# A change to a kernel

A Trainium2 kernel in raw Bass. Each change is traced through the code before it is run; then its result is given, and at the end why.

## The inputs

From the reference program:

~~~python
D_MODEL = 1024
BATCH = 1
SEQ = 256
DEPTH = 2
CHUNK = 64
N_EVEN = (DEPTH + 1) // 2
N_ODD = DEPTH // 2
POOL_WINDOWS = (2, 4, 8, 16)
N_POOL_GROUPS = 4
POOL_WIDTH = D_MODEL // 2
POOL_GROUP = POOL_WIDTH // N_POOL_GROUPS
SB_HEAD_DIM = 64
SB_HEADS = (D_MODEL // 2) // SB_HEAD_DIM
SB_WIDTH = SB_HEADS * SB_HEAD_DIM
SB_BLOCK = 128
IN_WIDTH = POOL_WIDTH + 3 * SB_WIDTH
MIX_WIDTH = POOL_WIDTH + SB_WIDTH
RW_HEAD = 64
RW_HEADS = D_MODEL // RW_HEAD
W_LORA = 64
A_LORA = 64
G_LORA = 160
GN_EPS = 64e-5
N_EXPERTS = 64
TOP_K = 8
N_GROUPS = 8
TOPK_GROUPS = 4
EXPERT_FF = 256
SHARED_FF = 256
ROUTED_SCALE = 2.5
MOE_BLOCK = 128
DN_ALPHA = (2.0 * DEPTH) ** 0.25
DN_BETA = (8.0 * DEPTH) ** -0.25
LN_EPS = 1e-5
kernel_name = 'hybrid_pool_stickbreak_rwkv7_moe'
~~~

The reference program's inputs, by name, type and shape:

~~~text
x: float32 [1, 256, 1024]
ln_mix_g: float32 [2, 1024]
ln_mix_b: float32 [2, 1024]
ln_ffn_g: float32 [2, 1024]
ln_ffn_b: float32 [2, 1024]
ab_w_in: float32 [1, 1024, 2048]
ab_pool_w: float32 [1, 4, 128, 128]
ab_pool_scale: float32 [1, 512]
ab_w_out: float32 [1, 1024, 1024]
rw_mu: float32 [1, 6, 1024]
rw_w_r: float32 [1, 1024, 1024]
rw_w_k: float32 [1, 1024, 1024]
rw_w_v: float32 [1, 1024, 1024]
rw_w_w1: float32 [1, 1024, 64]
rw_w_w2: float32 [1, 64, 1024]
rw_w0: float32 [1, 1024]
rw_a1: float32 [1, 1024, 64]
rw_a2: float32 [1, 64, 1024]
rw_a0: float32 [1, 1024]
rw_g1: float32 [1, 1024, 160]
rw_g2: float32 [1, 160, 1024]
rw_k_k: float32 [1, 1024]
rw_k_a: float32 [1, 1024]
rw_r_k: float32 [1, 16, 64]
rw_lnx_g: float32 [1, 1024]
rw_lnx_b: float32 [1, 1024]
rw_w_o: float32 [1, 1024, 1024]
moe_w_router: float32 [2, 1024, 64]
moe_e_bias: float32 [2, 64]
moe_w_gate: float32 [2, 64, 1024, 256]
moe_w_up: float32 [2, 64, 1024, 256]
moe_w_down: float32 [2, 64, 256, 1024]
moe_ws_gate: float32 [2, 1024, 256]
moe_ws_up: float32 [2, 1024, 256]
moe_ws_down: float32 [2, 256, 1024]
~~~

## The kernel

This version passes the check below. Parts that the changes do not touch are left out, as marked.

~~~python
import math
from contextlib import ExitStack
import numpy as np
import concourse.bass as bass
from concourse import mybir
P = 128
D = 1024
T = 256
TT = T // P
KT = D // P
E = 64
FF = 256
# ... lines 13 to 17 left out
CAP = 48
NR = -(-T // CAP) - 1
NOV = 2 * -(-T * 8 // (2 * CAP))
PAIRS = E // 2
OCTS = E // 8
EX = 4
# ... lines 24 to 29 stand in the diff
GN_EPS = 64e-5
CDEC = math.exp(-0.5)
BIG = 1.0e30
LEVELS = 5
CB = 256
F32 = mybir.dt.float32
# ... lines 36 to 48 left out
    def sync(self):
        self.eng.wait_ge(self.sem, self.base + self.n)
    def enter(self, i, first, per):
        self.start, self.per = self.base + self.n, per
# ... lines 53 to 56 left out
def program(nc, a):
    ctx = ExitStack()
    with ctx:
        def sb(name, shape, dt=F32):
            return ctx.enter_context(nc.sbuf_tensor(name, shape, dt))
        def sem(name):
            return ctx.enter_context(nc.semaphore(name))
        X = sb("X", [P, TT, D])
        xT = sb("xT", [P, KT, T])
        GB = sb("GB", [P, 2, D])
        RING = sb("RING", [P, 3, 6144])
        WR = sb("WR", [P, 2, KT, E])
        EB = sb("EB", [P, 2, E])
        ident = sb("ident", [P, P])
        identh = sb("identh", [P, P // 2])
        identb = identh[:, :].bitcast(BF16)
        ones = sb("ones", [P, P])
        before = sb("before", [P, P])
        bones = sb("bones", [P, P])
# ... lines 76 to 82 stand in the diff
        MU = sb("MU", [P, 6, KT])
        VEC = sb("VEC", [P, 8, KT])
        V_W0, V_A0, V_KK, V_KA, V_RK, V_LG, V_LB, V_1KA = range(8)
        thr = sb("thr", [P, NR])
        rbase = sb("rbase", [P, NR])
        iotap = sb("iotap", [P, NOV])
        ecol = sb("ecol", [P, 1])
        ioi = sb("ioi", [P, T + 1], I32)
        elist = sb("elist", [1, NOV], I32)
        stat = sb("stat", [P, 2, 6])
        mv = sb("mv", [P, TT, 5])
        LNT = sb("LNT", [P, 2, KT])
        cnti = sb("cnti", [1, 4], I32)
        AFL = 25300
        PS = ctx.enter_context(nc.psum_tensor("PS", [P, 8, 512], F32))
        AR_BASE = -(-nc.sbuf_base // 64) * 64
        AR = nc.alloc_sbuf_tensor_at("AR", [P, AFL], F32, offset=AR_BASE)
        def split_parts(name, at, *shape):
            return nc.alloc_sbuf_tensor_at(name, [P, *shape], F32R, offset=AR_BASE + 4 * at)
        class Area:
            def __init__(self, buf, at=0, end=None):
                self.buf, self.at, self.end = buf, at, end
            def __call__(self, *shape):
# ... lines 106 to 112 left out
                return v.rearrange(f"p ({' '.join(names)}) -> p {' '.join(names)}",
                                   **{c: s for c, s in zip(names, shape)})
# ... lines 115 to 130 left out
        am.at = -(-am.at // 16) * 16
# ... lines 132 to 183 left out
        LMT = AR[:, AFL - 9 * P:AFL].rearrange("p (l t) -> p l t", l=9)
# ... lines 185 to 193 left out
        PSC = a0b(4)
# ... lines 195 to 214 left out
        DCE = a1_(NCH, KT)
# ... lines 216 to 234 left out
        area_b = Area(flat, 6144, 18432)
        def take(*shape):
            n = int(np.prod(shape))
            return (area_a if area_a.at + n <= area_a.end else area_b)(*shape)
        half_rows = [slice(0, CH), slice(CH, P)]
# ... lines 240 to 247 stand in the diff
        GMB = [take(KT, 2, CH) for _ in range(NCH)]
        GMK = [take(KT, 2, CH) for _ in range(NCH)]
        UU = AT.rearrange("p k t -> p (k t)").rearrange("p (c k t) -> p c k t", c=NCH, k=KT)
        SS = KTT.rearrange("p k t -> p (k t)").rearrange("p (c k t) -> p c k t", c=NCH, k=KT)
        RES = xT[:, :, :].rearrange("p k t -> p (k t)").rearrange("p (t d) -> p t d", t=TT)
# ... lines 253 to 275 left out
        def copy_turned(eng, copy, st, n):
            eng.wait_ge(s_tr, 4 * st + n + 1)
            copy(xT[:, 4 * (n % 2):4 * (n % 2) + 4, P * (n // 2):P * (n // 2) + P],
# ... lines 279 to 293 left out
        def split_x(g, link, st, t):
# ... lines 295 to 298 left out
            nc.gpsimd.tensor_tensor(XL[:, t, :, :], by_chunk, XH[:, t, :, :], ALU.subtract).then_inc(moe_shared["x_split"], 1)
# ... lines 300 to 337 left out
        def gp_scaled(link, t, cols):
            link(nc.gpsimd.tensor_tensor(X[:, t, cols], X[:, t, cols], GB[:, 0, cols], ALU.mult))
            link.sync()
            nc.gpsimd.tensor_tensor(X[:, t, cols], X[:, t, cols], GB[:, 1, cols], ALU.add).then_inc(s_zg, 1)
        LAST_GP = (512, 256)
        def norm_last(v, link):
            v.wait_ge(s_gb, 32 * 4)
            for t in range(TT):
# ... lines 346 to 354 left out
                if LAST_GP[t] < 512:
                    cols = slice(LAST_GP[t], 512)
# ... lines 357 to 359 left out
                    nc.vector.tensor_tensor(X[:, t, cols], X[:, t, cols], GB[:, 1, cols], ALU.add).then_inc(s_zv, 1)
# ... lines 361 to 380 left out
        def load_ln(sp, st):
# ... lines 382 to 387 left out
            sp.dma_start(GB[:, 0, :], g[l:l + 1, :].to_broadcast([P, D])).then_inc(s_gb, 16)
            sp.dma_start(GB[:, 1, :], b[l:l + 1, :].to_broadcast([P, D])).then_inc(s_gb, 16)
# ... lines 390 to 466 left out
        def copy_tiles(s, dst, tile0, iters):
            with s.Fori(0, iters) as i:
                for n in range(4):
                    s.wait_ge(s_pj, 4 * i + (tile0 + n + 1))
                    nc.scalar.copy(dst[:, ds(4 * i + n, 1), :], PS[:, 4 + n:5 + n, 0:T]).then_inc(s_pe, 1)
        def constants(g):
# ... lines 473 to 491 left out
            keep(LMT[:, 7, :], [[1, P]], 0, -1, ALU.is_gt)
            keep(LMT[:, 8, :], [[1, P]], 0, -1, ALU.is_ge)
# ... lines 494 to 499 left out
            for c in range(NCH):
                link(nc.gpsimd.memset(m01[:, c * CH:c * CH + 1], 0.0))
            link(nc.gpsimd.memset(Z1[:, :, T:T + 1], 1.0))
            link.sync()
            for lv in range(LEVELS + 2):
                low = lv <= LEVELS
                w = 1 << (lv if low else 0)
                nb = P // (2 * w)
                v = LMT[:, lv, :].rearrange("p (n t) -> p n t", t=2 * w)
                lo, hi = v[:, :, 0:w], v[:, :, w:2 * w]
                link(nc.gpsimd.memset(hi if low else lo, 0.0))
                first = w if low else 0
                for pattern, base, mult in (([[-2 * w, nb], [0, w]], -first, 1),
                                            ([[2 * w, nb], [0, w]], first + w - 1, -1)):
                    keep(lo if low else hi, pattern, base, mult, ALU.is_ge)
                    link.sync()
            for rows in half_rows:
                link(nc.gpsimd.tensor_copy(E64[rows, :], ident[rows, rows]))
                link.sync()
# ... lines 519 to 529 stand in the diff
            link(nc.gpsimd.memset(iotab[:, CAP:B], 4.0 * T))
            link(nc.gpsimd.tensor_copy(iotab[:, 0:CAP], ioi[:, 0:CAP]))
            link(nc.gpsimd.tensor_copy(iotap[:, :], ioi[:, 0:NOV]))
            link(nc.gpsimd.tensor_copy(ecol[:, :], ioi[:, T:T + 1]))
            link(nc.gpsimd.tensor_scalar(thr[:, :], ioi[:, 1:NR + 1], float(CAP), None, ALU.mult))
            link(nc.gpsimd.tensor_scalar(rbase[:, :], ioi[:, 1:NR + 1], -float(CAP), 1.0, ALU.mult, ALU.add))
            link.sync()
            g.sem_inc(s_const, 1)
        L = []
# ... lines 539 to 553 left out
        def sp_mix0(sp):
# ... lines 555 to 562 left out
            sp.dma_start(EB[:, :, :].rearrange("p l e -> p (l e)"),
                         a["moe_e_bias"].rearrange("(o l) e -> o (l e)", o=1).to_broadcast([P, 2 * E])).then_inc(s_vec, 16)
# ... lines 565 to 582 left out
        def gp_mix0(g):
# ... lines 584 to 587 left out
            for lv, dst in enumerate([WS1, WS2, WS1, WS2]):
# ... lines 589 to 593 left out
                nc.gpsimd.tensor_tensor(DIF[:, lv, :], DIF[:, lv, :], UQK[:, lv, :], ALU.subtract).then_inc(s_dif, 1)
# ... lines 595 to 651 left out
        def act_mix0(s):
# ... lines 653 to 657 left out
            def turned(q):
                s.wait_ge(s_wt, q + 1)
                for n in range(4):
                    ins = nc.scalar.copy(WT[:, 4 * n:4 * n + 4, :], PS[:, 2 * q + n, :].rearrange("p (m q) -> p m q", m=4))
                ins.then_inc(s_wtc, 1)
# ... lines 663 to 667 left out
            nc.scalar.activation(FFT[:, :, 0:T], ZM[:, :, :], ACT.Sigmoid, scale=-1.0).then_inc(s_sig, 1)
            nc.scalar.activation(BET[:, :, :], ZM[:, :, :], ACT.Sigmoid).then_inc(s_sig, 1)
            for n in range(4):
                s.wait_ge(s_pj, 12 + n + 1)
                nc.scalar.copy(V0[:, n % 2, (n // 2) * CB:(n // 2) * CB + CB], PS[:, 4 + n, 0:CB]).then_inc(s_pe, 1)
            turned(0)
            s.wait_ge(s_yp, 1)
            for g in range(4):
                nc.scalar.activation(CAT[:, g, :], PS[:, 4 + g // 2, (g % 2) * T:(g % 2) * T + T], ACT.Copy,
                                     scale=PSC[:, g:g + 1]).then_inc(s_cat, 1)
# ... lines 678 to 680 left out
            nc.scalar.activation(FFT[:, :, 0:T], ZM[:, :, :], ACT.Sigmoid, scale=-1.0).then_inc(s_sig, 1)
# ... lines 682 to 684 left out
        def dve_mix0(v, link):
# ... lines 686 to 689 left out
            for q in range(TT):
# ... lines 691 to 693 left out
                for n in range(4):
                    nc.vector.scalar_tensor_tensor(
                        out=ZM[:, 2 * n:2 * n + 2, :], in0=PS[:, 4 * q + n, :].rearrange("p (h k) -> p h k", h=2),
                        scalar=HD ** -0.5, in1=MQ[:, q:q + 1, :].to_broadcast([P, 2, T]),
# ... lines 698 to 709 left out
        names = ["input_turned", "first_keys", "head_maps_ready", "keys_scaled", "head_squares_done",
# ... lines 711 to 713 left out
                 "gate_out", "gram_done", "gram_masked", "unit_ready", "turned", "turned_copied",
                 "residual_ready", "rhs_done", "rhs_ready", "solution_done", "solution_ready", "increment_done",
                 "state_ready", "y_done", "y_copied", "variance_ready", "deviation_ready", "normed_ready", "result_turned", "result_ready", "rhs_begun", "y_begun"]
        names += [n + str(w) for w in range(2) for n in ("seed_ready", "product_done", "factor_ready",
                                                         "inverse_done", "inverse_ready", "turned_inverse_done",
                                                         "turned_inverse_ready")]
        r = {n: sem("rwkv_" + n) for n in names}
        s_rw = [*s_wl, *s_wo]
        s_lg = sem("gate_weights_loaded")
        RW0 = (16 * 5, 16 * 5, 16, 16)
# ... lines 724 to 731 stand in the diff
        def masked_by(*grams):
            return max(masked_order.index(g) for g in grams) + 1
        def gram_bank(c, n):
            if n < 2:
                return (0, 4, 2, 6)[c] + n
            return (2, 6)[c % 2] + n % 2
        def token_rows(h, c):
            return half_rows[(c % 2) ^ h]
        def token_cols(h, c):
            q = 2 * (c // 2) + ((c % 2) ^ h)
            return slice(q * CH, (q + 1) * CH)
# ... lines 743 to 745 left out
        def sp_mix1(sp):
            sp.wait_ge(s_res, 4 * TT)
            for dst, src in [(w1, a["rw_w_w1"][0].rearrange("(p k) c -> p k c", k=KT)),
                             (a1w, a["rw_a1"][0].rearrange("(p k) c -> p k c", k=KT)),
                             (w2a2[0:64, :], a["rw_w_w2"][0]), (w2a2[64:128, :], a["rw_a2"][0])]:
                sp.dma_start(dst, src).then_inc(s_lw, 16)
            load_ln(sp, 2)
            for dst, src in [(g1, a["rw_g1"][0].rearrange("(p k) c -> p k c", k=KT)), (g2a, a["rw_g2"][0][0:P, :])]:
                sp.dma_start(dst, src).then_inc(s_lg, 16)
# ... lines 755 to 770 left out
            for dst, name in ((LG, "rw_lnx_g"), (LB, "rw_lnx_b")):
                sp.dma_start(dst, a[name][0:1, :].to_broadcast([P, D])).then_inc(r["norm_params_loaded"], 16)
            sp.wait_ge(r["y_done"], NCH)
# ... lines 774 to 778 left out
        def dve_mix1(v, link):
            V = nc.vector
# ... lines 781 to 831 left out
            V.tensor_scalar(SSQ, PS[:, 1, 0:T], 1e-24, None, ALU.max).then_inc(r["head_squares_guarded"], 1)
# ... lines 833 to 843 left out
            V.tensor_tensor(flat2(SG), flat2(T3), flat2(SG), ALU.subtract).then_inc(r["log_decay_ready"], 1)
            v.wait_ge(r["root_ready"], 1)
            V.reciprocal(SSQ, SSQ).then_inc(r["norm_ready"], 1)
            v.wait_ge(r["keys_scaled"], 1)
            V.tensor_tensor(flat2(KTT), flat2(KTT), flat2(T2), ALU.mult).then_inc(r["keys_mixed"], 1)
# ... lines 849 to 862 left out
            link(V.tensor_copy(by_tile[half_rows[0], :, :, :], ends[half_rows[0], :, :, :]))
            for par in range(2):
                link(V.tensor_copy(by_tile[half_rows[1], :, par, :], ends[half_rows[1], :, 1 - par, :]))
            link.sync()
            link(V.tensor_tensor(flat2(AT), flat2(AT), flat2(T3), ALU.mult))
# ... lines 868 to 870 left out
            for k in range(KT):
                ins = V.scalar_tensor_tensor(out=T1[:, k, :], in0=KTT[:, k, :], scalar=VEC[:, V_RK, k:k + 1],
# ... lines 873 to 875 left out
            link(V.tensor_tensor(flat2(RT), flat2(RT), flat2(T2), ALU.mult))
            link(V.tensor_tensor(flat2(KTT), flat2(KTT), flat2(T3), ALU.mult))
# ... lines 878 to 882 left out
        def dve_core(v, link):
            V = nc.vector
            wide = lambda m, n: m.rearrange("p (h o) -> p h o", o=1).to_broadcast([P, n, CH])
            bank = lambda b: PS[:, b, :].rearrange("p (k t) -> p k t", k=KT)
            mask = MKC[:, :, :].rearrange("p (o m) t -> p o (m t)", o=1).to_broadcast([P, 4, P])
            def masked(c, n):
                m, part = n // 2, n % 2
                v.wait_ge(r["gram_done"], gram_order.index((c // 2, n)) + 1)
                dst = (GMB, GMK)[m][c][:, 4 * part:4 * part + 4, :, :].rearrange("p k m t -> p k (m t)")
                V.tensor_tensor(dst, PS[:, gram_bank(c, n), :].rearrange("p (k f) -> p k f", k=4), mask,
                                ALU.mult).then_inc(r["gram_masked"], 1)
            def factor(c, lv):
# ... lines 895 to 904 stand in the diff
            def state(c):
                v.wait_ge(r["increment_done"], c + 1)
                dst, decay = SS[:, c + 1, :, :], wide(DCE[:, c, :], KT)
                if c == 0:
                    V.tensor_tensor(dst, bank(6), decay, ALU.mult).then_inc(r["state_ready"], 1)
                else:
                    link(V.tensor_tensor(dst, bank(6), SS[:, c, :, :], ALU.add))
                    link.sync()
                    V.tensor_tensor(dst, dst, decay, ALU.mult).then_inc(r["state_ready"], 1)
            def stats(t):
                v.wait_ge(r["y_copied"], 2 * t + 2)
                for h in range(16):
                    link(V.bn_stats(STS[:, t, h, :], YTK[:, t, h * HD:(h + 1) * HD]))
            def moments(t):
                link.sync()
                for h in range(16):
                    link(V.bn_aggr(MVS[:, t, h, :], STS[:, t, h, :]))
                link.sync()
                V.tensor_scalar(RS[:, t, :], MVS[:, t, :, 1], GN_EPS, None, ALU.add).then_inc(r["variance_ready"], 1)
            def normed(t):
                v.wait_ge(r["deviation_ready"], t + 1)
                link(V.reciprocal(RS[:, t, :], RS[:, t, :]))
                link.sync()
                v.wait_ge(r["residual_ready"], t + 1)
                for part in range(2):
                    heads = [(h, slice(h * HD, (h + 1) * HD)) for h in range(8 * part, 8 * part + 8)]
                    for h, cols in heads:
                        link(V.scalar_tensor_tensor(out=YTK[:, t, cols], in0=YTK[:, t, cols], scalar=MVS[:, t, h, 0:1],
                                                    in1=LG[:, cols], op0=ALU.subtract, op1=ALU.mult))
                    link.sync()
                    for h, cols in heads:
                        ins = V.scalar_tensor_tensor(out=YTK[:, t, cols], in0=YTK[:, t, cols], scalar=RS[:, t, h:h + 1],
                                                     in1=RES[:, t, cols], op0=ALU.mult, op1=ALU.add)
                    ins.then_inc(r["normed_ready"], 1)
            def gated(t):
                for c in range(2):
                    v.wait_ge(r["result_turned"], 2 * t + c + 1)
                    n = t * P + c * CH
                    V.tensor_tensor(KTT[:, :, n:n + CH], bank(4 + 2 * t + c), GTT[:, :, n:n + CH],
# ... lines 944 to 972 stand in the diff
            factor(2, 1)
            factor(3, 1)
            state(0)
            factor(2, 2)
            factor(3, 2)
            factor(2, 3)
            factor(3, 3)
            solution(1)
            state(1)
            factor(2, 4)
            factor(3, 4)
            factor(2, 5)
            factor(3, 5)
# ... lines 986 to 995 left out
        def act_mix1(s):
            A = nc.scalar
            flat2 = lambda m: m.rearrange("p k t -> p (k t)")
            for t in range(TT):
                act_normed(s, 1, t)
                s.wait_ge(s_tr, 4 * 2 + 2 * t + 2)
                for k in range(4, KT):
                    ins = A.activation(xT[:, k, t * P:(t + 1) * P], PS[:, 5 + 2 * t, (k - 4) * P:(k - 3) * P], ACT.Identity,
                                       scale=LNT[:, 0, k:k + 1], bias=LNT[:, 1, k:k + 1])
                ins.then_inc(r["input_turned"], 1)
            for t in range(TT):
                tile = slice(t * P, (t + 1) * P)
                for b in range(2):
# ... lines 1009 to 1013 left out
                    for n in range(4):
                        ins = A.activation(RT[:, 4 * b + n, tile], PS[:, 2 * t + b, n * P:(n + 1) * P], ACT.Square,
                                           scale=VEC[:, V_KK, 4 * b + n:4 * b + n + 1])
                    ins.then_inc(s_pe, 2)
            s.wait_ge(s_lh, 1)
            A.activation(LH[0:64, 0, :], PS[0:64, 0, 0:T], ACT.Tanh).then_inc(s_lhc, 1)
            A.copy(LH[64:128, 0, :], PS[64:128, 0, 0:T]).then_inc(s_lhc, 1)
            def receptance(tiles):
                for n in tiles:
                    s.wait_ge(s_pj, TR + n + 1)
                    A.copy(RT[:, n, :], PS[:, 4 + n % 4, 0:T]).then_inc(s_pe, 1)
            def low_ranks(h):
                for n in range(4 * h, 4 * h + 4):
                    s.wait_ge(r["low_ranks_out"], n // 2 + 1)
                    for m in range(2):
                        A.activation((SG, AT)[m][:, n, :], PS[:, 2 * m + n % 4 // 2, (n % 2) * T:(n % 2) * T + T],
                                     ACT.Sigmoid, bias=VEC[:, V_W0 + m, n:n + 1]).then_inc(r["low_ranks_copied"], 1)
            def values(tiles):
                for n in tiles:
                    s.wait_ge(s_pj, TV + n + 1)
                    A.copy(V1[:, n % 2, (n // 2) * CB:(n // 2) * CB + CB], PS[:, 4 + n % 4, 0:CB]).then_inc(s_pe, 1)
# ... lines 1035 to 1038 left out
            A.activation(SSQ, SSQ, ACT.Sqrt).then_inc(r["root_ready"], 1)
# ... lines 1040 to 1042 left out
            A.activation(flat2(T2), flat2(T3), ACT.Exp, scale=-CDEC)
            A.activation(flat2(SG), flat2(SG), ACT.Exp, scale=-CDEC)
            A.activation(flat2(T3), flat2(T3), ACT.Exp, scale=CDEC).then_inc(r["decays_ready"], 1)
# ... lines 1046 to 1048 left out
            A.activation(LH[:, 2, :], PS[:, 0, 0:T], ACT.Sigmoid).then_inc(s_lhc, 1)
            A.activation(LH[:, 3, :], PS[:, 1, 0:T], ACT.Sigmoid).then_inc(s_lhc, 1)
            values(range(2, 4))
            s.wait_ge(r["bonus_done"], 1)
            A.copy(BONT[:, :, :].rearrange("p t h -> p (t h)"), PS[:, 3, 0:TT * 16]).then_inc(r["bonus_ready"], 1)
            for n in range(4):
                s.wait_ge(r["gate_out"], n + 1)
                A.copy(GTT[:, n::4, :], PS[:, n, :].rearrange("p (m t) -> p m t", m=2))
            values(range(4, 8))
            s.wait_ge(s_pe, 4 + PROJECTED)
            act_core(s)
# ... lines 1060 to 1065 stand in the diff
                A.copy((BTK, KTK)[m][t][:, 4 * part:4 * part + 4, :],
                       PS[:, (2, 3, 6, 7)[n % 4], :].rearrange("p (k t) -> p k t", k=4)).then_inc(r["turned_copied"], 1)
            def inverse(c, lv):
# ... lines 1069 to 1078 stand in the diff
            def y_out(c):
                s.wait_ge(r["y_done"], c + 1)
                for h in range(2):
                    rows = token_rows(h, c)
                    ins = A.copy(YTK[rows, c // 2, :].rearrange("p (k h d) -> p k h d", h=2, d=HD)[:, :, h, :],
                                 PS[rows, 7, :].rearrange("p (k d) -> p k d", k=KT))
                ins.then_inc(r["y_copied"], 1)
# ... lines 1086 to 1098 stand in the diff
            rhs(0)
            inverse(2, 1)
            inverse(3, 1)
            rhs(1)
            inverse(2, 2)
            inverse(3, 2)
            y_out(0)
            inverse(2, 3)
            inverse(3, 3)
            inverse(2, 4)
            inverse(3, 4)
            rhs(2)
            y_out(1)
            inverse(2, 5)
            inverse(3, 5)
# ... lines 1114 to 1116 left out
            s.wait_ge(r["solution_done"], NCH)
            A.activation(UU[:, NCH - 1, :, :], bank(3), ACT.Copy, scale=-1.0).then_inc(r["solution_ready"], 1)
            y_out(3)
            deviation(1)
        def gp_mix1(g):
# ... lines 1122 to 1125 left out
            for t in range(TT):
# ... lines 1127 to 1129 left out
                gp_scaled(link, t, slice(0, D))
# ... lines 1131 to 1134 left out
                link(G.affine_select(out=OWN, in_=OWN, compare_op=ALU.is_ge, fill=0.0, base=base, pattern=pattern,
                                     channel_multiplier=mult))
                link.sync()
            link(G.tensor_copy(WIN[:, P - 2:P], bones[:, 0:P:HD]))
            link.sync()
            g.sem_inc(r["head_maps_ready"], 1)
# ... lines 1141 to 1150 stand in the diff
            for t in range(TT):
                link(G.tensor_tensor(RES[:, t, :].rearrange("p (h d) -> p h d", h=16),
                                     V1[:, t, :].rearrange("p (h d) -> p h d", h=16),
                                     BONT[:, t, :].rearrange("p (h o) -> p h o", o=1).to_broadcast([P, 16, HD]),
# ... lines 1155 to 1164 stand in the diff
            nc.gpsimd.tensor_tensor(low, low, E64[:, :].rearrange("p (o t) -> p o t", o=1).to_broadcast([P, KT, CH]),
                                    ALU.add).then_inc(r["unit_ready"], 1)
        def seed(g, c):
            g.wait_ge(r["unit_ready"], c + 1)
            nc.gpsimd.tensor_tensor(DT[c], GMB[c][:, :, 0, :],
                                    SMT[:, :].rearrange("p (o t) -> p o t", o=1).to_broadcast([P, KT, CH]),
                                    ALU.mult).then_inc(r[f"seed_ready{c % 2}"], 1)
        def pe_mix1(pe):
            mm = nc.tensor.matmul
            def heads_chunk(m, tile0, c, x, x_whole=None):
                pe.wait_ge(s_rw[c], RW0[c] + 16 * (m + 1))
                w = RWC[c].rearrange("p (k c) -> p k c", k=KT)
                for j in range(2):
                    n = 2 * c + j
                    pe.wait_ge(s_pe, tile0 + n + 1)
                    for k in range(KT):
                        if x_whole and n == 0 and k == KT // 2:
                            pe.wait_ge(s_xm, x_whole)
                        for h in range(2):
                            ins = mm(PS[half_rows[h], 4 + n % 4, 0:T], w[:, k, j * P + h * HD:j * P + (h + 1) * HD],
                                     swapped(x[:, k, :]) if h else x[:, k, :], start=(k == 0), stop=(k == KT - 1))
                    ins.then_inc(s_pj, 1)
            def values_chunk(c, x):
# ... lines 1188 to 1190 left out
                for t in range(TT):
                    pe.wait_ge(s_pe, TV + 2 * c + t + 1)
                    for h in range(2):
                        for k in range(KT):
                            for q in range(2):
                                n = t * P + (q ^ h) * CH
# ... lines 1197 to 1272 left out
            for n, w in enumerate((g1[:, :, 0:P], g1b.rearrange("p k o c -> p k (o c)"))):
                for k in range(KT):
                    ins = mm(PS[:, n, 0:T], w[:, k, :], XMIX[0][:, k, :], start=(k == 0), stop=(k == KT - 1))
# ... lines 1276 to 1278 left out
            for t in range(TT):
                for k in range(KT):
                    ins = mm(PS[:, 3, 16 * t + 2 * k:16 * t + 2 * k + 2], T1[:, k, t * P:(t + 1) * P], bones[:, 0:P:HD],
# ... lines 1282 to 1286 left out
            for n in range(KT):
                mm(PS[:, n % 4, (n // 4) * T:(n // 4) * T + T], g2a[:, n * P:(n + 1) * P], LH[:, 2, :],
                   start=(n < 4), stop=False, skip_group_check=True)
            for n in range(KT):
                rows = slice(32 * (n % 4), 32 * (n % 4) + 32)
                ins = mm(PS[:, n % 4, (n // 4) * T:(n // 4) * T + T], g2b[rows, n * P:(n + 1) * P], LH[rows, 3, :],
                         start=False, stop=True, skip_group_check=True)
# ... lines 1294 to 1300 left out
        def pe_core(pe):
            mm = nc.tensor.matmul
            col = lambda k: slice(k * CH, (k + 1) * CH)
            values = lambda k, h, c: V1[token_rows(h, c), c // 2, k * P + h * HD:k * P + (h + 1) * HD]
            def grams(pair, n):
                if n >= 2:
# ... lines 1307 to 1312 stand in the diff
                            cols = token_cols(h, c)
                            ins = mm(PS[token_rows(h, c), gram_bank(c, n), (k % 4) * P:(k % 4) * P + P],
                                     (AT, KTT)[m][half_rows[h], k, cols], SGRT[half_rows[h], :, k, cols],
                                     start=True, stop=True)
                ins.then_inc(r["gram_done"], 1)
            def product(c, lv):
                w, wave = c % 2, c // 2
                if lv == 0:
                    pe.wait_ge(r["unit_ready"], c + 1)
                elif lv == 1:
                    pe.wait_ge(r[f"factor_ready{w}"], (LEVELS + 1) * wave + 1)
# ... lines 1324 to 1337 stand in the diff
                pe.wait_ge(r[f"factor_ready{w}"], (LEVELS + 1) * wave + lv + 1)
                if lv == 1:
# ... lines 1340 to 1365 stand in the diff
                ins.then_inc(r["turned"], 1)
            def rhs_values(c):
                if c == 0:
                    pe.wait_ge(r["turned_copied"], 8)
                else:
                    pe.wait_ge(r["rhs_ready"], c)
                for k, h in core:
                    rows = token_rows(h, c)
                    ins = mm(PS[rows, 2, col(k)], GMK[c][rows, k, 0, :], values(k, h, c), start=(k == 0), stop=(c == 0),
                             skip_group_check=True)
                ins.then_inc(r["rhs_begun"] if c else r["rhs_done"], 1)
            def rhs_state(c):
                pe.wait_ge(r["rhs_begun"], c)
                pe.wait_ge(r["state_ready"], c)
                for k, h in core:
                    rows = token_rows(h, c)
                    ins = mm(PS[rows, 2, col(k)], SG[half_rows[h], k, token_cols(h, c)], SS[half_rows[h], c, k, :],
                             start=False, stop=True, skip_group_check=True)
                ins.then_inc(r["rhs_done"], 1)
            def solve(c):
                w = c % 2
                pe.wait_ge(r[f"turned_inverse_ready{w}"], LEVELS * (c // 2) + LEVELS)
# ... lines 1388 to 1396 stand in the diff
                    pe.wait_ge(r["state_ready"], c)
                for k, h in core:
                    rows = token_rows(h, c)
                    mm(PS[half_rows[h], 6, col(k)], KTK[c // 2][rows, k, h * HD:(h + 1) * HD], values(k, h, c),
                       start=(k == 0), stop=False, skip_group_check=True)
            def grow_solution(c):
                pe.wait_ge(r["solution_ready"], c + 1)
                for k, h in core:
                    rows = token_rows(h, c)
                    ins = mm(PS[half_rows[h], 6, col(k)], BTK[c // 2][rows, k, h * HD:(h + 1) * HD], UU[rows, c, k, :],
                             start=False, stop=True, skip_group_check=True)
                ins.then_inc(r["increment_done"], 1)
            def result_state(c):
                pe.wait_ge(r["y_copied"], c)
                for k, h in core:
                    ins = mm(PS[token_rows(h, c), 7, col(k)], RT[half_rows[h], k, token_cols(h, c)],
                             SS[half_rows[h], c, k, :], start=(k == 0), stop=False, skip_group_check=True)
                ins.then_inc(r["y_begun"], 1)
            def result(c):
                if c % 2:
                    pe.wait_ge(r["y_begun"], c)
                for k, h in core:
                    rows = token_rows(h, c)
                    mm(PS[rows, 7, col(k)], GMK[c][rows, k, 1, :], values(k, h, c), start=(c == 0 and k == 0), stop=False,
                       skip_group_check=True)
                pe.wait_ge(r["solution_ready"], c + 1)
                for k, h in core:
                    rows = token_rows(h, c)
                    ins = mm(PS[rows, 7, col(k)], GMB[c][rows, k, 1, :], UU[rows, c, k, :], start=False, stop=True,
                             skip_group_check=True)
                ins.then_inc(r["y_done"], 1)
            def turn_result(t):
                for part in range(2):
                    pe.wait_ge(r["normed_ready"], 2 * t + part + 1)
                    for c in range(2):
                        for k, h in core[8 * part:8 * part + 8]:
                            rows = token_rows(h, c)
                            ins = mm(PS[half_rows[h], 4 + 2 * t + c, col(k)],
                                     YTK[rows, t, k * P + h * HD:k * P + (h + 1) * HD], ident[rows, rows],
                                     start=True, stop=True)
                        if part:
# ... lines 1438 to 1480 stand in the diff
            product(2, 1)
            product(3, 1)
            solve(0)
            grow_values(0)
            inverse(2, 1)
            inverse(3, 1)
            grow_solution(0)
            rhs_values(1)
            product(2, 2)
            product(3, 2)
            rhs_state(1)
            inverse(2, 2)
            inverse(3, 2)
            result(0)
            product(2, 3)
            product(3, 3)
# ... lines 1497 to 1499 left out
            inverse(2, 3)
            inverse(3, 3)
            grow_solution(1)
            rhs_values(2)
            product(2, 4)
            product(3, 4)
            result(1)
            inverse(2, 4)
            inverse(3, 4)
            rhs_state(2)
            product(2, 5)
            product(3, 5)
# ... lines 1512 to 1543 left out
        def moe_view(l):
            q = moe_shared | {n: sem(f"l{l}_{n}") for n in over_names}
# ... lines 1546 to 1569 left out
            def loads(sp):
# ... lines 1571 to 1583 left out
                def load_experts(pair, experts):
                    sp.wait_ge(q["gate_up_done"], pair - 1 + past["gate_up_done"])
                    for e, s in experts:
                        load_gate_up(sp, e, s)
                    sp.wait_ge(q["down"], 2 * (pair - 1) + past["down"])
# ... lines 1589 to 1693 left out
            def shared_down(pe, t, h):
                for f in range(FT):
                    ins = nc.tensor.matmul(PS[:, 2 * t + h, :], HS[:, f, t * P:(t + 1) * P],
                                           wslot(-1)[2][:, f, h * 512:(h + 1) * 512], start=False, stop=True,
                                           skip_group_check=True)
                return ins
            def pe_pair(pe, i, p, oct_, more, first=False, last=False, spare=False):
# ... lines 1701 to 1728 left out
                ins.then_inc(q["turned"], 1)
# ... lines 1730 to 1747 left out
            def pe_moe(pe):
# ... lines 1749 to 1792 left out
                turn_map(pe, 0).then_inc(q["turned"], 1)
# ... lines 1794 to 1866 left out
            def copy_map(s, buf):
                nc.scalar.copy(OHT[:, buf, :, :].rearrange("p t c -> p (t c)"), map_bank).then_inc(q["map_copied"], 1)
            def act_pair(s, i, p, oct_, more, last=False):
# ... lines 1870 to 1875 left out
                if p == 3 and more:
                    for n in range(1, KT, 2):
                        wait_gathered(s, n, oct_ + 1)
                        copy_gathered(nc.scalar.copy, n).then_inc(q["odd_copied"], 1)
                for h in range(2):
                    s.wait_ge(q["down"], 2 * i + h + 1 + past["down"])
                    nc.scalar.copy(YS[:, 0, h * 512:(h + 1) * 512], PS[:, 5 + h, :]).then_inc(q["high"], 1)
            def residual(n):
                nc.scalar.activation(PS[:, n, :], X[:, n // 2, (n % 2) * 512:(n % 2) * 512 + 512], ACT.Copy,
                                     scale=ALPHA).then_inc(s_pre, 1)
            def act_moe(s):
# ... lines 1887 to 1893 left out
                copy_gathered(nc.scalar.copy, 1).then_inc(q["odd_copied"], 1)
                s.wait_ge(q["gates_ready"], 1 + past["gates_ready"])
                copy_map(s, 0)
                for n in range(3, KT, 2):
                    wait_gathered(s, n, 0)
                    copy_gathered(nc.scalar.copy, n).then_inc(q["odd_copied"], 1)
# ... lines 1900 to 1948 left out
            def dve_pair(v, i, p, oct_, more, last=False):
# ... lines 1950 to 1953 left out
                v.wait_ge(q["turned"], i + 2 + past["turned"])
# ... lines 1955 to 1964 left out
                for h in range(2):
                    v.wait_ge(q["high"], 2 * i + h + 1 + past["high"])
                    nc.vector.tensor_tensor(YS[:, 1, h * 512:(h + 1) * 512], PS[:, 5 + h, :],
                                            YS[:, 0, h * 512:(h + 1) * 512], ALU.subtract).then_inc(q["low"], 1)
            def dve_route(v, link):
                pair = lambda m: m[:, :, :].rearrange("p t e -> p (t e)")
# ... lines 1971 to 2033 left out
            def dve_moe(v, link):
# ... lines 2035 to 2038 left out
                v.wait_ge(q["turned"], 1 + past["turned"])
# ... lines 2040 to 2145 left out
        with nc.Block() as block:
            @block.sync
            def _(sp):
# ... lines 2149 to 2154 left out
            def _(g):
# ... lines 2156 to 2162 left out
            def _(s):
# ... lines 2164 to 2172 left out
            def _(v):
# ... lines 2174 to 2182 left out
            def _(pe):
# ... lines 2184 to 2207 left out
~~~

## The check

Each version is built for the chip and then run in the instruction-level simulator with its race detector on. The run must end, and the outputs must be finite and agree with the reference within bounds. A version can fail by a data race, a semaphore race, a deadlock, NaN or inf, wrong values, a read of memory that it has not written, or a refusal by the build. The simulator fills memory that was never written with NaN and refuses most reads of bytes that still belong to an earlier tile. The race detector takes semaphore waits and drains, with what follows from them, as order. Queue order serves between TensorE's matmuls and transposes, except in the row-tile case below; on another engine it does not order a compute instruction's write after an earlier compute instruction's read, whatever the distance. It also counts as data races, when nothing orders them, two engines on one PSUM bank and 32-partition quadrant, reads included; two matmuls from different row tiles of one tiling mode into one bank and quadrant; and two Pool instructions in which different Q7 cores both read or both write the same 16 partitions, the cores being counted from each operand's start partition. A wait on an engine's compute instruction covers its earlier compute instructions. Most reads of SBUF or PSUM bytes last written under another tensor's name are refused, padding included.

## Change 1, to the kernel above

~~~diff
--- before.py
+++ after.py
@@ -24,6 +24,7 @@
 H0 = 8
 HD = 64
 CH = 64
+HB = CH // 2
 NCH = T // CH
 ALPHA = 4.0 ** 0.25
 LN_EPS = 1e-5
@@ -76,7 +77,7 @@
         iotab = sb("iotab", [P, B])
         tri8 = sb("tri8", [P, NG, NG])
         MKC = sb("MKC", [P, 2, CH])
-        SM = sb("SM", [P, LEVELS + 1, CH])
+        SM = sb("SM", [P, LEVELS + 1, HB])
         SMT = sb("SMT", [P, CH])
         E64 = sb("E64", [P, CH])
         m01 = sb("m01", [P, T])
@@ -240,8 +241,8 @@
         R1 = take(2, KT, CH)
         LB = R1.rearrange("p n k t -> p (n k t)")
         LG = take(D)
-        DG = [take(KT, CH) for _ in range(2)]
-        XI = [take(KT, CH) for _ in range(2)]
+        DG = [take(KT, HB) for _ in range(2)]
+        XI = [take(KT, HB) for _ in range(2)]
         KTK = [take(KT, P) for _ in range(TT)]
         BTK = [take(KT, P) for _ in range(TT)]
         DT = [take(KT, CH) for _ in range(NCH)]
@@ -519,11 +520,14 @@
                 link(nc.gpsimd.tensor_copy(MKC[rows, :, :], LMT[rows, 7:9, rows]))
                 link.sync()
             for rows in half_rows:
-                eye = E64[rows, :].rearrange("p (o t) -> p o t", o=1).to_broadcast([CH, LEVELS + 1, CH])
-                link(nc.gpsimd.tensor_tensor(SM[rows, :, :], eye, LMT[rows, 0:LEVELS + 1, rows], ALU.subtract))
-                link.sync()
                 link(nc.gpsimd.tensor_tensor(SMT[rows, :], E64[rows, :], LMT[rows, LEVELS + 1, rows], ALU.subtract))
                 link.sync()
+            for n in range(4):
+                rows = slice(HB * n, HB * n + HB)
+                eye = ident[rows, rows].rearrange("p (o t) -> p o t", o=1).to_broadcast([HB, LEVELS, HB])
+                link(nc.gpsimd.tensor_tensor(SM[rows, 0:LEVELS, :], eye, LMT[rows, 0:LEVELS, rows], ALU.subtract))
+                link.sync()
+            link(nc.gpsimd.memset(SM[:, LEVELS, :], -1.0))
             for g_, win in enumerate((2, 4, 8, 16)):
                 link(nc.gpsimd.tensor_scalar(ICN[:, g_, :], ioi[:, 0:T], 1.0, float(win), ALU.add, ALU.min))
             link(nc.gpsimd.tensor_copy(identb, ident[:, :]))
@@ -724,8 +728,10 @@
         TK, TR, TV = range(16, 40, 8)
         PROJECTED = 40
         core = [(k, h) for k in range(KT) for h in range(2)]
-        lower = [slice(0, 32), slice(CH, CH + 32)]
-        upper = [slice(32, CH), slice(CH + 32, P)]
+        blk = lambda k: slice(k * HB, (k + 1) * HB)
+        lower = [slice(0, HB), slice(CH, CH + HB)]
+        upper = [slice(HB, CH), slice(CH + HB, P)]
+        own = [slice(0, HB), slice(HB, CH)]
         first_part = [(0, 0), (0, 1), (1, 0), (1, 1)]
         masked_order = first_part + [(2, 0), (3, 0), (2, 1), (3, 1), (0, 2), (1, 2), (0, 3), (1, 3), (2, 2), (3, 2), (2, 3), (3, 3)]
         gram_order = [(0, 0), (0, 1), (1, 0), (1, 1), (0, 2), (0, 3), (1, 2), (1, 3)]
@@ -895,10 +901,8 @@
                 w = c % 2
                 v.wait_ge(r[f"product_done{w}"], (LEVELS + 1) * (c // 2) + lv + 1)
                 dst = XI[w] if lv else DG[w]
-                cols = slice(0, 32 if lv == LEVELS else CH)
-                V.tensor_tensor(dst[:, :, cols], bank(4 * w)[:, :, cols],
-                                SM[:, lv:lv + 1, cols].to_broadcast([P, KT, cols.stop]),
-                                ALU.mult).then_inc(r[f"factor_ready{w}"], 1)
+                V.tensor_tensor(dst, PS[:, 4 * w, 0:KT * HB].rearrange("p (k t) -> p k t", k=KT),
+                                SM[:, lv:lv + 1, :].to_broadcast([P, KT, HB]), ALU.mult).then_inc(r[f"factor_ready{w}"], 1)
             def solution(c):
                 v.wait_ge(r["solution_done"], c + 1)
                 V.tensor_scalar(UU[:, c, :, :], bank(3), -1.0, None, ALU.mult).then_inc(r["solution_ready"], 1)
@@ -944,29 +948,11 @@
                                     ALU.mult).then_inc(r["result_ready"], 1)
             for g in first_part:
                 masked(*g)
-            factor(0, 0)
-            masked(2, 0)
-            factor(1, 0)
-            masked(3, 0)
-            factor(0, 1)
-            masked(2, 1)
-            factor(1, 1)
-            masked(3, 1)
-            masked(0, 2)
-            masked(1, 2)
-            factor(0, 2)
-            masked(0, 3)
-            factor(1, 2)
-            masked(1, 3)
-            masked(2, 2)
-            masked(3, 2)
-            factor(0, 3)
-            masked(2, 3)
-            factor(1, 3)
-            masked(3, 3)
-            for lv in range(4, LEVELS + 1):
+            for lv in range(LEVELS + 1):
                 factor(0, lv)
                 factor(1, lv)
+                masked(*masked_order[4 + 2 * lv])
+                masked(*masked_order[5 + 2 * lv])
             factor(2, 0)
             factor(3, 0)
             solution(0)
@@ -1060,6 +1046,7 @@
         def act_core(s):
             A = nc.scalar
             bank = lambda b: PS[:, b, :].rearrange("p (k t) -> p k t", k=KT)
+            blocks = lambda b: PS[:, b, 0:KT * HB].rearrange("p (k t) -> p k t", k=KT)
             def turned(n):
                 s.wait_ge(r["turned"], n + 1)
                 t, m, part = n // 4, n % 4 // 2, n % 2
@@ -1069,10 +1056,10 @@
                 w, wave = c % 2, c // 2
                 if lv < LEVELS:
                     s.wait_ge(r[f"inverse_done{w}"], (LEVELS - 1) * wave + lv)
-                    A.copy(DG[w], bank(4 * w)).then_inc(r[f"inverse_ready{w}"], 1)
+                    A.copy(DG[w], blocks(4 * w)).then_inc(r[f"inverse_ready{w}"], 1)
                 s.wait_ge(r[f"turned_inverse_done{w}"], LEVELS * wave + lv)
-                cols = slice(32 if lv == LEVELS else 0, CH)
-                A.copy(DT[c][:, :, cols], bank(4 * w + 1)[:, :, cols]).then_inc(r[f"turned_inverse_ready{w}"], 1)
+                cols = own[lv == LEVELS]
+                A.copy(DT[c][:, :, cols], blocks(4 * w + 1)).then_inc(r[f"turned_inverse_ready{w}"], 1)
             def rhs(c):
                 s.wait_ge(r["rhs_done"], c + 1)
                 A.copy(R1[:, c % 2, :, :], bank(2)).then_inc(r["rhs_ready"], 1)
@@ -1086,13 +1073,11 @@
             def deviation(t):
                 s.wait_ge(r["variance_ready"], t + 1)
                 A.activation(RS[:, t, :], RS[:, t, :], ACT.Sqrt).then_inc(r["deviation_ready"], 1)
-            for lv in range(1, LEVELS):
+            for n in range(4):
+                turned(n)
+            for lv in range(1, LEVELS + 1):
                 inverse(0, lv)
                 inverse(1, lv)
-            for n in range(4):
-                turned(n)
-            inverse(0, LEVELS)
-            inverse(1, LEVELS)
             for n in range(4, 8):
                 turned(n)
             s.wait_ge(r["residual_ready"], TT)
@@ -1141,10 +1126,11 @@
             g.wait_ge(s_lg, 16 * 6)
             G.tensor_copy(g1b, g1[:, :, P:160].rearrange("p k (o c) -> p k o c", o=1).to_broadcast([P, KT, 4, 32])).then_inc(
                 r["gate_weights_copied"], 1)
-            for c in range(2):
+            for c in range(0, NCH, 2):
                 unit(g, c)
-            for c in range(2):
+                unit(g, c + 1)
                 seed(g, c)
+                seed(g, c + 1)
             g.wait_ge(r["bonus_ready"], 1)
             g.wait_ge(s_pe, 4 + PROJECTED)
             g.wait_ge(r["norm_params_loaded"], 32)
@@ -1155,10 +1141,6 @@
                                      ALU.mult))
                 link.sync()
                 G.tensor_tensor(RES[:, t, :], RES[:, t, :], LB, ALU.add).then_inc(r["residual_ready"], 1)
-            for c in range(2, 4):
-                unit(g, c)
-            for c in range(2, 4):
-                seed(g, c)
         def unit(g, c):
             g.wait_ge(r["gram_masked"], masked_by((c, 0), (c, 1)))
             low = GMB[c][:, :, 0, :]
@@ -1307,6 +1289,8 @@
                     pe.wait_ge(r["gram_masked"], masked_by(*{(0, 2): ((2, 0), (3, 0)), (0, 3): ((2, 1), (3, 1)),
                                                              (1, 2): ((0, 2), (1, 2)), (1, 3): ((0, 3), (1, 3))}[pair, n]))
                 m, part = n // 2, n % 2
+                if pair == 1 and n < 2:
+                    pe.wait_ge(r["turned_copied"], 3 + n)
                 for k in range(4 * part, 4 * part + 4):
                     for c in (2 * pair, 2 * pair + 1):
                         for h in range(2):
@@ -1324,14 +1308,13 @@
                 else:
                     pe.wait_ge(r[f"inverse_ready{w}"], (LEVELS - 1) * wave + lv - 1)
                 for k, h in core:
-                    rows = token_rows(h, c)
+                    lo, hi = lower[(c % 2) ^ h], upper[(c % 2) ^ h]
                     if lv == LEVELS:
-                        lo, hi = lower[(c % 2) ^ h], upper[(c % 2) ^ h]
-                        ins = mm(PS[hi, 4 * w, k * CH:k * CH + 32], GMB[c][lo, k, 0, 32:CH], DG[w][lo, k, 0:32],
-                                 start=True, stop=True)
+                        ins = mm(PS[hi, 4 * w, blk(k)], GMB[c][lo, k, 0, own[1]], DG[w][lo, k, :], start=True, stop=True)
                     else:
-                        ins = mm(PS[rows, 4 * w, col(k)], GMB[c][rows, k, 0, :],
-                                 DG[w][rows, k, :] if lv else ident[rows, rows], start=True, stop=True)
+                        for rows, cols in zip((lo, hi), own):
+                            ins = mm(PS[rows, 4 * w, blk(k)], GMB[c][rows, k, 0, cols],
+                                     DG[w][rows, k, :] if lv else ident[rows, rows], start=True, stop=True)
                 ins.then_inc(r[f"product_done{w}"], 1)
             def inverse(c, lv):
                 w, wave = c % 2, c // 2
@@ -1340,26 +1323,25 @@
                     pe.wait_ge(r[f"seed_ready{w}"], wave + 1)
                 if LEVELS * wave + lv > 1:
                     pe.wait_ge(r[f"turned_inverse_ready{w}"], LEVELS * wave + lv - 1)
+                known = own if lv == 1 else [own[0], own[0]]
                 if lv < LEVELS:
                     for k, h in core:
-                        rows = token_rows(h, c)
-                        ins = mm(PS[rows, 4 * w, col(k)], DT[c][rows, k, :], XI[w][rows, k, :], start=True, stop=True)
+                        for rows, cols in zip((lower[(c % 2) ^ h], upper[(c % 2) ^ h]), known):
+                            ins = mm(PS[rows, 4 * w, blk(k)], DT[c][rows, k, cols], XI[w][rows, k, :], start=True, stop=True)
                     ins.then_inc(r[f"inverse_done{w}"], 1)
                 for k, h in core:
-                    rows = token_rows(h, c)
+                    lo, hi = lower[(c % 2) ^ h], upper[(c % 2) ^ h]
                     if lv == LEVELS:
-                        lo, hi = lower[(c % 2) ^ h], upper[(c % 2) ^ h]
-                        ins = mm(PS[lo, 4 * w + 1, k * CH + 32:(k + 1) * CH], XI[w][hi, k, 0:32], DT[c][hi, k, 32:CH],
-                                 start=True, stop=True)
+                        ins = mm(PS[lo, 4 * w + 1, blk(k)], XI[w][hi, k, :], DT[c][hi, k, own[0]], start=True, stop=True)
                     else:
-                        ins = mm(PS[rows, 4 * w + 1, col(k)], XI[w][rows, k, :], DT[c][rows, k, :], start=True, stop=True)
+                        for rows, cols in zip((lo, hi), known):
+                            ins = mm(PS[rows, 4 * w + 1, blk(k)], XI[w][rows, k, :], DT[c][rows, k, cols],
+                                     start=True, stop=True)
                 ins.then_inc(r[f"turned_inverse_done{w}"], 1)
             def turn(n):
                 t, m, part, b = n // 4, n % 4 // 2, n % 2, (2, 3, 6, 7)[n % 4]
-                if n < 4:
-                    pe.wait_ge(r["gram_masked"], masked_by((2 + n // 2, 2 + n % 2)))
-                else:
-                    pe.wait_ge(r["turned_copied"], n - 3)
+                if n >= 4:
+                    pe.wait_ge(r["gram_masked"], masked_by((n // 2, 2 + n % 2)))
                 for k in range(4):
                     ins = nc.tensor.transpose(PS[:, b, k * P:(k + 1) * P],
                                               (AT, KTT)[m][:, 4 * part + k, t * P:(t + 1) * P], ident[:, :])
@@ -1388,9 +1370,16 @@
                 pe.wait_ge(r["rhs_ready"], c + 1)
                 if c:
                     pe.wait_ge(r["solution_ready"], c)
-                for k, h in core:
-                    rows = token_rows(h, c)
-                    ins = mm(PS[rows, 3, col(k)], DT[c][rows, k, :], R1[rows, c % 2, k, :], start=True, stop=True)
+                for n in range(KT + 2):
+                    for h in range(2):
+                        lo, hi = lower[(c % 2) ^ h], upper[(c % 2) ^ h]
+                        if n < KT:
+                            mm(PS[lo, 3, col(n)], DT[c][lo, n, own[0]], R1[lo, c % 2, n, :], start=True, stop=True)
+                            mm(PS[hi, 3, col(n)], DT[c][lo, n, own[1]], R1[lo, c % 2, n, :], start=(n == 0), stop=False,
+                               skip_group_check=True)
+                        if n >= 2:
+                            ins = mm(PS[hi, 3, col(n - 2)], DT[c][hi, n - 2, own[0]], R1[hi, c % 2, n - 2, :], start=False,
+                                     stop=True, skip_group_check=True)
                 ins.then_inc(r["solution_done"], 1)
             def grow_values(c):
                 if c:
@@ -1438,43 +1427,40 @@
                             ins.then_inc(r["result_turned"], 1)
             def loaded(c):
                 pe.wait_ge(s_rw[(2, 3, 0, 1)[c]], RW0[(2, 3, 0, 1)[c]] + 16 * 4)
-            for pair in range(2):
-                for n in range(2):
-                    grams(pair, n)
+            grams(0, 0)
+            grams(0, 1)
+            for n in range(4):
+                turn(n)
             product(0, 0)
+            grams(1, 0)
             product(1, 0)
-            grams(0, 2)
+            grams(1, 1)
             product(0, 1)
             product(1, 1)
             inverse(0, 1)
+            inverse(1, 1)
+            grams(0, 2)
+            product(0, 2)
+            product(1, 2)
             grams(0, 3)
-            inverse(1, 1)
-            product(0, 2)
-            grams(1, 2)
-            product(1, 2)
             inverse(0, 2)
-            grams(1, 3)
             inverse(1, 2)
             product(0, 3)
             product(1, 3)
+            grams(1, 2)
             inverse(0, 3)
             inverse(1, 3)
             product(0, 4)
             product(1, 4)
-            turn(0)
-            turn(1)
+            grams(1, 3)
             inverse(0, 4)
             inverse(1, 4)
-            turn(2)
-            turn(3)
             product(0, 5)
             product(1, 5)
-            turn(4)
-            turn(5)
             inverse(0, 5)
             inverse(1, 5)
-            turn(6)
-            turn(7)
+            for n in range(4, 8):
+                turn(n)
             product(2, 0)
             product(3, 0)
             rhs_values(0)
~~~

### Trace

**Step 1. The hunks in order.**
1. `HB = 32`.
2. `SM` narrows to `[P, 6, 32]`.
3. `DG` and `XI` narrow to `(KT, 32)`, so later `take` addresses shift.
4. `constants`: `SM` is built in four 32-row blocks and level 5 is memset to -1.
5. New slices `blk` and `own`.
6. DVE `factor` reads `PS[:, 4w, 0:256]` on all 128 partitions.
7. DVE order: two `factor`, then two `masked`, per level.
8. ACT helper `blocks`.
9. ACT `inverse` copies into `DT[c][:, :, own[lv == LEVELS]]`.
10. ACT `turned(0..3)` moves first.
11. and 12. Pool `unit` and `seed` for c = 2, 3 move ahead of the residual.
13. `grams(1, n<2)` waits on `turned_copied`.
14. and 15. PE `product` and `inverse` use 32×32 tiles in banks 0, 1, 4, 5. The waits in `turn` change.
16. `solve` is split into three matmuls into bank 3.
17. PE order.

**Step 2. Row tiles in `product` and `inverse`.** A tile's row follows the start partition of `lhsT`/`rhs`, and its column follows the output's start partition. For lv < 5, operands on `rows` write `PS[rows, ...]`: row 0 to quadrant 0, row 32 to quadrant 1, and so on.

At lv = 5, `product` writes `PS[hi, 4w]` from row `lo`. The earlier writer of that quadrant is `inverse(c,4)` from row `hi`, a different row tile of the same 32×32 mode. The wait `inverse_ready{w}` follows ACT's copy, which waited on `inverse_done`, so the two are ordered.

`inverse(c,5)` writes `PS[lo, 4w+1]` from row `hi`, behind `turned_inverse_ready`. The next wave's `inverse(c,1)` waits on the same semaphore with 5. `product(2,0)` writes `PS[hi, 0]` from row `hi` after `product(0,5)` from row `lo`. PE's wait `factor_ready0 >= 6` in `inverse(0,5)` lies between them. These waits hold.

**Step 3. `solve(0)` by hand.** For h = 0, lo = 0:32 and hi = 32:64. For h = 1, lo = 64:96 and hi = 96:128. Each matmul has K = 32 and M = 32 with 64 columns, so all share one tiling mode.
- n = 0, h = 0: `mm(PS[lo, 3, col(0)], DT[c][lo, ...])` goes from row tile 0 to quadrant 0. `mm(PS[hi, 3, col(0)], DT[c][lo, n, own[1]], R1[lo, ...])` goes from row tile 0 to quadrant 1.
- n = 1: the same at `col(1)`.
- n = 2, h = 0: `mm(PS[hi, 3, col(2)], DT[c][lo, ...])` goes from row tile 0 to bank 3, quadrant 1. The next instruction is `mm(PS[hi, 3, col(n - 2)], DT[c][hi, n - 2, own[0]], R1[hi, ...])`, from row tile 32 to bank 3, quadrant 1.
- n = 2, h = 1: row tiles 64 and 96 both write quadrant 3.
- The pattern repeats to n = 7. At n = 8 and 9 only the row-`hi` matmuls remain.

Is there an order between the two row tiles? The waits in `solve` (`turned_inverse_ready`, `rhs_ready`, `solution_ready`) all precede the loop. The only increment is `solution_done` on the last matmul. The lag of two columns gives distance but no wait.

The Trainium skill, "PSUM — Partial Sum Buffer", says that different row tiles cannot use one bank at the same time, that software must synchronise them, and that another address in the same bank and quadrant still collides. The check counts such a pair as a data race and does not accept queue order across row tiles. This is a data race in `solve(0)`.

The old `solve` wrote `PS[rows, 3]` from `DT[c][rows]`, one row tile per half, so the pairing is new.

**Step 4. Is `solve(0)` reached? First, deadlock.**
- `turn(0..3)` has no wait. ACT runs `turned(0..3)` first, so `turned_copied` reaches 3 and 4 for `grams(1,0)` and `grams(1,1)`.
- DVE `first_part` needs `gram_done` 1 and 2, which are PE's first two groups. That gives `gram_masked = 4`.
- `unit(0)` needs 2 and `unit(1)` needs 4, so `product(0,0)` and `product(1,0)` run.
- DVE lv = 0 runs `factor(0,0)`, `factor(1,0)`, `masked(2,0)` and `masked(3,0)`, which need `gram_done >= 3`.
- lv = 1 needs `product(.,1)` and `gram_done >= 4`, both issued earlier. The count becomes 8.
- `unit(2)` needs 7 and `unit(3)` needs 8. Both come after `seed(0)` and `seed(1)`, which `inverse(.,1)` awaits.
- `grams(0,2)` needs 6. `grams(0,3)` needs 8. `grams(1,2)` needs 10, from DVE lv = 2, after `product(.,2)` and `gram_done` 5. `grams(1,3)` needs 12, from lv = 3.
- `turn(4..7)` needs `masked_by((2,2))` = 13, `(2,3)` = 15, `(3,2)` = 14 and `(3,3)` = 16. DVE reaches these at lv = 4 and 5, with `gram_done` 7 and 8 already issued.

PE's gram order still matches `gram_order`, and DVE's order matches `masked_order` (indices 4 to 15). No cycle appears.

**Step 5. Semaphore counts.** Wave 0 waits `seed_ready0 >= 1`. Could `seed(2)` supply it? `seed(0)` and `seed(2)` are both Pool instructions in order. `seed(2)` now runs early, and its increment is not ordered after PE's wait for 1 by an obvious chain: `unit(2)` needs count 7, from `masked(2,1)`, after `factor(1,1)`, which does not follow `inverse(0,1)`. The counter only rises from one engine, and value 1 is first met by `seed(0)`. The same holds for `unit_ready`. One wait has one meaning here.

**Step 6. Banks 2, 3, 6, 7.** `turn(0..3)` writes them early.
- `grams(1,0)` writes banks 2 and 6 after copies 1 to 3, and `grams(1,1)` writes banks 3 and 7 after copy 4. Both are covered.
- `turn(4)` writes bank 2. Its last reader is `masked(2,2)`, with `gram_bank(2,2) = 2`, which is the awaited one. Banks 3, 6 and 7 match likewise.
- The removed wait `turned_copied >= n-3` is replaced by PE's earlier wait for 4.
- The waits ahead of `pe_core`, which would have to cover the earlier users of these banks before `turn(0)`, such as ACT's read of `PS[:, 3]` for `BONT` and the `GTT` copies, are in lines left out. In the old order `grams(1,0)` and `grams(1,1)` wrote the same banks unwaited at nearly the same place. A gap here would also be a data race.
- `BTK[0]` and `KTK[0]` are now written earlier and at shifted addresses in `RING`. Their earlier tenants' lines are left out, and a clash would again be a race.

**Step 7. Written bytes.** `factor(c,5)` reads all partitions of `PS[:, 4w, 0:256]`. The `lo` rows hold finite data from `inverse(c,4)`, which ACT finished reading before `product(c,5)` was issued. `XI[lo]` is not used at lv = 5.

`DT[c]` is seeded in full. At lv = 1 `known = own` picks the diagonal blocks, and after that ACT packs them into columns 0:32. At lv = 5 ACT writes columns 32:64 on all rows, while PE reads `DT[c][hi, k, own[0]]`, which is disjoint. `SM` levels 0 to 4 are written on four blocks and level 5 by the memset.

**Step 8. Legality and flags.** Operands start at 0, 32, 64 or 96. The passing lv = 5 matmuls already use partition 96 (`hi` = 96:128) as operand and as output. In `constants` all operands of each Pool op share `rows`, and `link.sync()` separates them. In `solve`, `start=(n == 0)` clears quadrant `hi` once, later columns overwrite, and the second matmul adds. `start=True` on `lo` touches only its own quadrant. The values are sound. SBUF use shrinks.

**Step 9. Forecast.** No deadlock, unwritten read or refusal shows in the printed lines. The pair of row tiles writing bank 3, quadrants 1 and 3, in `solve(0)` has no wait between them on any schedule, so it ranks first. The possible earlier faults of step 6 are of the same kind. The run is expected to stop with a data race.

Verdict before the run: it fails with a data race (chance of passing: 10 in 100).

### Result

The version failed with a data race.

~~~text
PsumBankConflict: PSUM bank conflict (core 0): PE WRITE(PS) and the earlier PE WRITE(PS) both use PSUM bank 3, partitions 32-63, and nothing orders them: the earlier instruction is PE instruction #3867 and engine PE is only synchronized with PE instructions through #3793. PSUM collision: two Tensor Engine matmuls from different row tiles (stationary operands at SBUF partitions 0 and 32, tiling mode 32x32) write the same PSUM bank quadrant (partitions 32-63 and 32-63) without ordering. The PE array runs different row tiles of one tiling mode concurrently; on trn2 this is NRT error 1004 (PSUM_COLLISION) at 4 or more fp32 columns per matmul and silently wrong sums at 1-2 columns.
Prior Instruction I-6561 :  PE Matmult out=[dt.float32@PS_set+132736:[[4096, 32], [1, 64]]] in=[dt.float32@AR_49_set+18928:[[25300, 32], [1, 64]], dt.float32@RING_set+7328:[[18432, 32], [1, 32]]] start_tensor_calc=False stop_tensor_calc=False tile_size=(32, 32) tile_position=(0, 32) 
Current Instruction I-6562 :  PE Matmult out=[dt.float32@PS_set+132608:[[4096, 32], [1, 64]]] in=[dt.float32@AR_49_set+828400:[[25300, 32], [1, 64]], dt.float32@RING_set+596992:[[18432, 32], [1, 32]]] start_tensor_calc=False stop_tensor_calc=True tile_size=(32, 32) tile_position=(32, 32) 
~~~

## Trying a fix

Step 3 already found this fault in `solve(0)`: instruction I-6561, tile position (0, 32), writes `col(2)`, and I-6562, tile position (32, 32), writes `col(0)`, both in bank 3, partitions 32-63. One repair is to put a completion wait between the row tiles.

~~~diff
--- before.py
+++ after.py
@@ -905,5 +905,5 @@
                                 SM[:, lv:lv + 1, :].to_broadcast([P, KT, HB]), ALU.mult).then_inc(r[f"factor_ready{w}"], 1)
             def solution(c):
-                v.wait_ge(r["solution_done"], c + 1)
+                v.wait_ge(r["solution_done"], 2 * c + 2)
                 V.tensor_scalar(UU[:, c, :, :], bank(3), -1.0, None, ALU.mult).then_inc(r["solution_ready"], 1)
             def state(c):
@@ -1100,5 +1100,5 @@
             y_out(2)
             rhs(3)
-            s.wait_ge(r["solution_done"], NCH)
+            s.wait_ge(r["solution_done"], 2 * NCH)
             A.activation(UU[:, NCH - 1, :, :], bank(3), ACT.Copy, scale=-1.0).then_inc(r["solution_ready"], 1)
             y_out(3)
@@ -1371,14 +1371,15 @@
                 if c:
                     pe.wait_ge(r["solution_ready"], c)
-                for n in range(KT + 2):
-                    for h in range(2):
-                        lo, hi = lower[(c % 2) ^ h], upper[(c % 2) ^ h]
-                        if n < KT:
-                            mm(PS[lo, 3, col(n)], DT[c][lo, n, own[0]], R1[lo, c % 2, n, :], start=True, stop=True)
-                            mm(PS[hi, 3, col(n)], DT[c][lo, n, own[1]], R1[lo, c % 2, n, :], start=(n == 0), stop=False,
-                               skip_group_check=True)
-                        if n >= 2:
-                            ins = mm(PS[hi, 3, col(n - 2)], DT[c][hi, n - 2, own[0]], R1[hi, c % 2, n - 2, :], start=False,
-                                     stop=True, skip_group_check=True)
+                for k, h in core:
+                    lo, hi = lower[(c % 2) ^ h], upper[(c % 2) ^ h]
+                    mm(PS[lo, 3, col(k)], DT[c][lo, k, own[0]], R1[lo, c % 2, k, :], start=True, stop=True)
+                    ins = mm(PS[hi, 3, col(k)], DT[c][lo, k, own[1]], R1[lo, c % 2, k, :], start=(k == 0), stop=False,
+                             skip_group_check=True)
+                ins.then_inc(r["solution_done"], 1)
+                pe.wait_ge(r["solution_done"], 2 * c + 1)
+                for k, h in core:
+                    hi = upper[(c % 2) ^ h]
+                    ins = mm(PS[hi, 3, col(k)], DT[c][hi, k, own[0]], R1[hi, c % 2, k, :], start=False, stop=True,
+                             skip_group_check=True)
                 ins.then_inc(r["solution_done"], 1)
             def grow_values(c):
~~~

All row-`lo` matmuls now complete before any row-`hi` matmul starts, and `solution_ready` separates one chunk from the next. `solution_done` rises twice per chunk, so the waits of DVE and ACT become 2c + 2 and 2 * NCH; a use of it in a left-out line would break. The other risk is a later fault that the first one hid, such as an earlier tenant of the shifted `RING` addresses. Passing is likelier than not. Chance of passing: 84 in 100.

The patched version passed the check.

The run confirms the one wait between row tiles and the doubled counts of `solution_done`; it was in the simulator, not on a chip. The patch cures the fault and keeps the split of `solve`. It gives up the two-column lag: within a chunk, each row-`hi` matmul follows all the row-`lo` ones. A completion wait was not the only possible repair, as the try's opening says: the old `solve`, with one row tile per half, needed none, but it has no split. The forecast's worries about left-out uses of `solution_done` and tenants of `RING` did not come true.

## Why change 1 failed

The Trainium skill, "PSUM — Partial Sum Buffer", gives the rule that decides: software must synchronise row tiles that share a bank. All the waits of the failing `solve` precede its loop. Before the change, `mm(PS[rows, 3, col(k)], DT[c][rows, k, :], ...)` kept one row tile per half, so no quadrant had two. A run on the chip would be harmed too: these matmuls write 64 fp32 columns each, well above the 4 at which error 1004 is raised.

The trace in hindsight. Step 3 decided it, with the exact pair.

Step 7's disjoint columns are true but not needed for order, and its "while PE reads `DT[c][hi, k, own[0]]`" must not be read as an overlap in time. ACT's lv = 5 copy waits on `turned_inverse_done`, raised by the last of those matmuls, so the read ends before the write.

Step 6's phrase "shifted addresses in `RING`" is false for `KTK[0]` and `BTK[0]`. The operands' addresses put `R1` in `AR` and `DT[c]` at word 7168 of `RING`, where `area_b` begins at 6144. So at most one of the five 1024-word tiles taken between them lies in `RING`, the last one, `BTK[1]`.

Step 6's doubts rested on left-out lines. The patched version keeps the change's order and addresses and passed, which settles those doubts and the deadlock question of step 4 in the simulator. It also bears out step 8's "The values are sound" within the check's bounds, for the same split products issued in another order. No second fault showed.

To carry over. When a matmul is split along its contraction into 32-row pieces that accumulate into one PSUM region, list each piece's operand start partition beside its output bank and quadrant. Two row tiles of one tiling mode on one bank and quadrant need a wait or an explicit drain between them; lagging by a few columns in the queue is not order.
